# A change to a kernel

A Trainium2 kernel in Tile for eight cores. Each change is traced through the code before it is run; then its result is given, and at the end why.

## The inputs

From the reference program:

~~~python
D_MODEL = 2048
BATCH = 1
SEQ = 256
DEPTH = 2
CHUNK = 64
N_MIXERS = 2
D_FF = 4 * D_MODEL
NORM_EPS = 1e-6
HGRN_EXPAND = 128
HGRN_HEADS = D_MODEL // HGRN_EXPAND
HGRN_DF = HGRN_HEADS * HGRN_EXPAND
HGRN_DV = D_MODEL // HGRN_HEADS
GLA_HEADS = 4
GLA_KEY_DIM = D_MODEL // 2
GLA_VALUE_DIM = D_MODEL
GLA_DK = GLA_KEY_DIM // GLA_HEADS
GLA_DV = GLA_VALUE_DIM // GLA_HEADS
GLA_GATE_RANK = 16
GLA_GATE_NORMALIZER = 16.0
N_HGRN_LAYERS = (DEPTH + 1) // 2
N_GLA_LAYERS = DEPTH // 2
kernel_name = "hybrid_hgrn2_gla_sqrelu_sandwich"
_drawn_inputs = setup_float32
def setup_float32(seed: int = 0) -> dict:
    key = jax.random.key(0)
    ks = jax.random.split(key, 20)
    nrm = lambda k, shape, s: jax.random.normal(k, shape, jnp.float32) * s
    gain = lambda k, shape: 1.0 + 0.02 * jax.random.normal(k, shape, jnp.float32)
    hgrn_in = 3 * HGRN_DF + D_MODEL
    gla_in = 2 * GLA_KEY_DIM + 2 * GLA_VALUE_DIM + GLA_GATE_RANK
    return {
        "x": jax.random.normal(ks[0], (BATCH, SEQ, D_MODEL), jnp.float32),
        "norm_mix_pre": gain(ks[1], (DEPTH, D_MODEL)),
        "norm_mix_post": gain(ks[2], (DEPTH, D_MODEL)),
        "norm_mlp_pre": gain(ks[3], (DEPTH, D_MODEL)),
        "norm_mlp_post": gain(ks[4], (DEPTH, D_MODEL)),
        "hgrn_w_in": nrm(ks[5], (N_HGRN_LAYERS, D_MODEL, hgrn_in), D_MODEL ** -0.5),
        "hgrn_lb_logits": nrm(ks[6], (DEPTH + 1, HGRN_DF), 0.1),
        "hgrn_norm": gain(ks[7], (N_HGRN_LAYERS, HGRN_DV)),
        "hgrn_w_out": nrm(ks[8], (N_HGRN_LAYERS, D_MODEL, D_MODEL), D_MODEL ** -0.5),
        "gla_w_in": nrm(ks[9], (N_GLA_LAYERS, D_MODEL, gla_in), D_MODEL ** -0.5),
        "gla_w_gk": nrm(ks[10], (N_GLA_LAYERS, GLA_GATE_RANK, GLA_KEY_DIM), GLA_GATE_RANK ** -0.5),
        "gla_b_gk": nrm(ks[11], (N_GLA_LAYERS, GLA_KEY_DIM), 0.1),
        "gla_norm": gain(ks[12], (N_GLA_LAYERS, GLA_DV)),
        "gla_w_out": nrm(ks[13], (N_GLA_LAYERS, D_MODEL, D_MODEL), D_MODEL ** -0.5),
        "mlp_w_up": nrm(ks[14], (DEPTH, D_MODEL, D_FF), D_MODEL ** -0.5),
        "mlp_w_down": nrm(ks[15], (DEPTH, D_FF, D_MODEL), D_FF ** -0.5),
    }
def setup_float32(seed=0):
    import zlib
    import numpy as np
    out = dict(_drawn_inputs(seed))
    spreads = {}
    factors = {'norm_mlp_pre': 2.724,
     'norm_mlp_post': 3.076,
     'hgrn_lb_logits': 6.56,
     'gla_norm': 44.984,
     'norm_mix_post': 2.803,
     'hgrn_norm': 2.83,
     'gla_b_gk': 3.546}
    for name, (base, spread) in spreads.items():
        noise = np.random.default_rng([zlib.crc32(name.encode()), seed]).standard_normal(out[name].shape)
        drawn = base * np.exp(spread * noise) if base else spread * noise
        out[name] = __import__('jax').numpy.asarray(drawn.astype(out[name].dtype))
    for name, factor in factors.items():
        out[name] = (out[name] * factor).astype(out[name].dtype)
    return out
def setup_inputs():
    return {k: jnp.asarray(v).astype(jnp.bfloat16) for k, v in setup_float32(0).items()}
~~~

## The kernel

This version passes the check below. Parts that the changes do not touch are left out, as marked.

~~~python
import math
import numpy as np
import ml_dtypes
import concourse.bass as bass
import concourse.tile as tile
from concourse.masks import make_identity
from concourse import mybir
ALL = ("core_a", "core_b", "hbm")
F32 = mybir.dt.float32
BF16 = mybir.dt.bfloat16
A = mybir.AluOpType
ACT = mybir.ActivationFunctionType
ET = mybir.EngineType
D = 2048
KT = 16
KP = 17
EPS = 1e-6
GROUPS = [list(range(8))]
LEVELS = [1, 2, 4, 8, 16, 32, 64]
CLIP = -40.0
def input_shard_spec():
    return {
        "hgrn_lb_logits": (None, ALL),
        "hgrn_w_out": (None, ALL, None),
        "gla_w_gk": (None, None, ("core_a", "core_b")),
        "gla_b_gk": (None, ("core_a", "core_b")),
        "gla_norm": (None, "hbm"),
        "gla_w_out": (None, ALL, None),
        "mlp_w_up": (None, None, ALL),
        "mlp_w_down": (None, ALL, None),
    }
def _masks():
    t = np.arange(128)
    m = np.zeros((128, 7, 64), np.float32)
    for li, s in enumerate(LEVELS):
        odd = t[(t // s) % 2 == 1]
        for c, i in enumerate(odd):
            j = t[(t // (2 * s) == i // (2 * s)) & ((t // s) % 2 == 0)]
            m[j, li, c] = 1.0
    return m.reshape(128, 448).astype(ml_dtypes.bfloat16)
class K:
    pass
def kernel(tc, ins, outs):
    nc = tc.nc
    out = outs[0]
    pid_pool = nc.gpsimd.partition_id()
    import contextlib
    es = contextlib.ExitStack()
    with es:
        P = es.enter_context(tc.sbuf_pool(name="persist", bufs=1))
        W = es.enter_context(tc.tile_pool(name="wts", bufs=1))
        T = es.enter_context(tc.tile_pool(name="tmp", bufs=2))
        PS = es.enter_context(tc.psum_pool(name="psum", bufs=1))
        es.enter_context(tc.manual_schedule(engines={ET.PE, ET.SP}))
        def mm_bank(name="mm"):
            return PS.tile([128, 512], F32, name=name, tag="mm", bufs=4)
        def att_bank(name="att"):
            return PS.tile([128, 512], F32, name=name, tag="att", bufs=3)
        def st_bank(name="st"):
            return PS.tile([128, 512], F32, name=name, tag="st", bufs=1)
        def order(inst, dep):
            info = mybir.DependencyInfo(mybir.DependencyClass.NoSync, mybir.DependencyReason.DATA)
            tc.add_manual_dep(inst.ins, dep.ins.name, info, reason="order")
        zero = P.tile([128, 512], BF16, name="zero")
        nc.vector.memset(zero[:], 0.0)
        def warm(n):
            wb = att_bank("warm")
            for _ in range(n):
                nc.tensor.matmul(wb[:], lhsT=zero[:, 0:128], rhs=zero[:], start=True, stop=True, skip_group_check=True)
# ... lines 70 to 72 left out
        def load_x(hf):
            t = W.tile([128, D], BF16, name=f"xin{hf}", tag=f"dn_{hf}")
            for c in range(4 - 2 * hf):
                w = D // (4 - 2 * hf)
                (nc.scalar if hf == 0 and c >= 2 else nc.sync).dma_start(out=t[:, c * w:(c + 1) * w], in_=x[0, hf * 128:(hf + 1) * 128, c * w:(c + 1) * w])
            xin.append(t)
        load_x(0)
        nc.scalar.preload_act_table_set("natural_log_exp_and_others")
        pid_sp = nc.sync.partition_id()
        identb = P.tile([128, 128], BF16, name="identb")
        make_identity(nc, identb[:])
        nw = P.tile([128, 128], BF16, name="nw")
        misc = P.tile([128, 128], BF16, name="misc")
        nc.vector.memset(misc[:], 0.0)
        keys = ("norm_mix_pre", "norm_mix_post", "norm_mlp_pre", "norm_mlp_post")
        def load_norm(eng, n):
            eng.dma_start(out=nw[n * 32:(n + 1) * 32, :], in_=ins[keys[n]][:, :].rearrange("l (k p) -> (l k) p", p=128))
        load_norm(nc.gpsimd, 0)
        nc.gpsimd.dma_start(out=misc[0:6, :], in_=ins["hgrn_lb_logits"][:, :].rearrange("l (h p) -> (l h) p", p=128))
        nc.gpsimd.dma_start(out=misc[6:7, :], in_=ins["hgrn_norm"][:, :])
        nc.gpsimd.dma_start(out=misc[7:9, :], in_=ins["gla_norm"][:, :].rearrange("o (h p) -> (o h) p", p=128))
        nc.gpsimd.dma_start(out=misc[9:11, :], in_=ins["gla_b_gk"][:, :].rearrange("o (h p) -> (o h) p", p=128))
        for n in range(1, 4):
            load_norm(nc.gpsimd, n)
        masks_d = nc.inline_tensor(_masks(), name="lvl_masks")
        masks = P.tile([128, 448], BF16, name="masks")
        nc.gpsimd.dma_start(out=masks[:], in_=masks_d[:])
        wgk = P.tile([128, 256], BF16, name="wgk")
        nc.vector.memset(wgk[:], 0.0)
        nc.gpsimd.dma_start(out=wgk[0:16, :], in_=ins["gla_w_gk"][0, :, :])
        ident = P.tile([128, 128], F32, name="ident")
        nc.gpsimd.tensor_copy(ident[:], identb[:])
        ones = P.tile([128, 128], F32, name="ones")
        nc.vector.memset(ones[:], 1.0)
        onesb = P.tile([128, 128], BF16, name="onesb")
        nc.vector.memset(onesb[:], 1.0)
        epst = P.tile([128, 1], F32, name="epst")
        nc.vector.memset(epst[:], EPS)
        lne = P.tile([128, 1], F32, name="lne")
        nc.vector.memset(lne[:], math.log(EPS * D / 128))
        c40 = P.tile([128, 1], F32, name="c40")
        nc.vector.memset(c40[:], -CLIP)
        def col_w(wt, base_cols, npieces, name, slot, ncols=256, off=None, L=None):
            ap = wt[0, :, :].rearrange("(k p) f -> p k f", p=128)
            t = W.tile([128, KT, ncols], BF16, name=name, tag=slot)
            step = KT // npieces
            for i in range(npieces):
                src = ap[:, i * step:(i + 1) * step, off if off is not None else bass.ds(base_cols, ncols)]
                if L is None:
                    nc.sync.dma_start(out=t[:, i * step:(i + 1) * step, :], in_=src)
                else:
                    L.add(t[:, i * step:(i + 1) * step, :], src)
            return t
        def after(insts, dep):
            if dep is None:
                return
            info = mybir.DependencyInfo(mybir.DependencyClass.Sync, mybir.DependencyReason.DATA)
            for i in insts:
                tc.add_manual_dep(i.ins, dep.ins.name, info, reason="dma turn")
        wi = ins["hgrn_w_in"]
        w1 = {}
        for key, base in (("f", 2048), ("q", 0), ("g", 6144), ("v", 4096)):
            if key == "g":
                load_x(1)
            w1[key] = col_w(wi, pid_sp * 256 + base, 4 if key in "fq" else 2, f"w1{key}", f"in_{key}")
        class Loads:
            def __init__(self):
                self.q = []
            def add(self, dst, src):
                self.q.append((dst, src))
            def go(self, n, dep=None):
                for dst, src in self.q[:n]:
                    after([nc.sync.dma_start(out=dst, in_=src)], dep)
                self.q = self.q[n:]
        def load_out(L, wt, name):
            t = W.tile([128, 2, D], BF16, name=name, tag="wout")
            L.add(t[:], wt[0, :, :].rearrange("(k p) f -> p k f", p=128))
            return t
        def load_up(L, l):
            tiles = []
            ap = ins["mlp_w_up"][l, :, :].rearrange("(k p) f -> p k f", p=128)
            for j in range(4):
                t = W.tile([128, KT, 256], BF16, name=f"up{l}_{j}", tag=f"up_{j}")
                for h in range(2):
                    L.add(t[:, 8 * h:8 * h + 8, :], ap[:, 8 * h:8 * h + 8, j * 256:(j + 1) * 256])
                tiles.append(t)
            return tiles
        def load_down(L, l):
            tiles = []
            ap = ins["mlp_w_down"][l, :, :].rearrange("(k p) f -> p k f", p=128)
            for j in range(4):
                t = W.tile([128, 8, 512], BF16, name=f"dn{l}_{j}", tag=f"dn_{j}")
                for h in range(2):
                    L.add(t[:, 4 * h:4 * h + 4, :], ap[:, 4 * h:4 * h + 4, j * 512:(j + 1) * 512])
                tiles.append(t)
            return tiles
        WN = P.tile([128, 128], F32, name="WN")
        MS = P.tile([128, 16], F32, name="MS")
        Hs = [P.tile([128, KT, 16], F32, name=f"H{hf}") for hf in range(2)]
        def wn(n, l):
            return WN[:, n * 32 + l * 16:n * 32 + (l + 1) * 16]
        ptm = PS.tile([128, 1024], BF16, name="ptm", tag="st", bufs=1)
        nc.tensor.transpose(ptm[:, 0:32], nw[0:32, :], identb[0:32, 0:32])
        WA = P.tile([128, 32], F32, name="WA")
        with tc.high_priority():
            wa_copy = nc.vector.tensor_copy(WA[:], ptm[:, 0:32])
        def late_consts():
            pt = PS.tile([128, 1024], BF16, name="ptc", tag="st", bufs=1)
            nc.tensor.transpose(pt[:, 128:256], misc[:], identb[:])
            nc.vector.tensor_copy(MS[:], pt[:, 128:144])
            lg = MS[:, 0:6].rearrange("p (l h) -> p h l", h=2)
            nc.vector.tensor_reduce(mx[:], lg, axis=mybir.AxisListType.X, op=A.max)
            nc.vector.tensor_tensor(le[:], lg, mx[:].unsqueeze(2).broadcast_to([128, 2, 3]), op=A.subtract)
            nc.scalar.activation(le[:], le[:], ACT.Exp)
            nc.vector.tensor_reduce(lsum[:], le[:], axis=mybir.AxisListType.X, op=A.add)
            nc.vector.reciprocal(lsum[:], lsum[:])
            nc.vector.tensor_tensor(lb[:], le[:, :, 0], lsum[:], op=A.mult)
            nc.vector.tensor_scalar(oml[:], lb[:], -1.0, 1.0, op0=A.mult, op1=A.add)
        def late_weights():
            pt = PS.tile([128, 1024], BF16, name="ptw", tag="st", bufs=1)
            nc.tensor.transpose(pt[:, 0:128], nw[:], identb[:])
            nc.vector.tensor_copy(WN[:], pt[:, 0:128])
            for l in range(2):
                nc.gpsimd.tensor_tensor(WW[:, l * 16:(l + 1) * 16], wn(1, l), wn(2, l), op=A.mult)
        WW = P.tile([128, 32], F32, name="WW")
        lb = P.tile([128, 2], F32, name="lb")
        oml = P.tile([128, 2], F32, name="oml")
        mx = P.tile([128, 2], F32, name="mx")
        le = P.tile([128, 2, 3], F32, name="le")
        lsum = P.tile([128, 2], F32, name="lsum")
        def power(o, i, scale, p, bias=None):
            l = T.tile([128, 256], F32, name="rsl", tag="rsl")
            n = 1
            for d in i.shape[1:]:
                n *= d
            lv = l[:, 0:n]
            if len(i.shape) == 3:
                lv = lv.rearrange("p (a b) -> p a b", b=i.shape[2])
            nc.scalar.activation(lv, i, ACT.Ln, bias=epst[:] if bias is None else bias, scale=scale)
            return nc.scalar.activation(o, lv, ACT.Exp, scale=p)
        def rsqrt(o, i, scale):
            return power(o, i, scale, -0.5)
        hn0 = []
        def x_norm(hf):
            xt = xin[hf]
            ss = T.tile([128, 4], F32, name=f"xss{hf}")
            jk = W.tile([128, 2048], F32, name=f"xjunk{hf}", tag=f"dn_{2 + hf}")
            s1 = T.tile([128, 1], F32, name=f"xs1{hf}")
            if hf == 0:
                for c in range(4):
                    cs = slice(c * 512, (c + 1) * 512)
                    if c < 2:
                        nc.vector.scalar_tensor_tensor(jk[:, cs], xt[:, cs], 1.0, xt[:, cs], op0=A.mult, op1=A.mult, accum_out=ss[:, c:c + 1])
                    else:
                        nc.scalar.activation(jk[:, cs], xt[:, cs], ACT.Square, accum_out=ss[:, c:c + 1])
                nc.vector.tensor_reduce(s1[:], ss[:], axis=mybir.AxisListType.X, op=A.add)
            else:
                for c in range(2):
                    cs = slice(c * 1024, (c + 1) * 1024)
                    order(nc.scalar.activation(jk[:, cs], xt[:, cs], ACT.Square, accum_out=ss[:, c:c + 1]), ini.sig)
                nc.vector.tensor_tensor(s1[:], ss[:, 0:1], ss[:, 1:2], op=A.add)
            rs = T.tile([128, 1], F32, name=f"xrs{hf}")
            rsqrt(rs[:], s1[:], 1.0 / D)
            dg = T.tile([128, 128], BF16, name="xdiag", tag="xdiag")
            nc.vector.tensor_scalar(dg[:], identb[:], rs[:], None, op0=A.mult)
            ini.rs = rs
            return dg
        def x_rows(dg):
            pb = st_bank("prs")
            nc.tensor.matmul(pb[:, 0:128], lhsT=onesb[:], rhs=dg[:], start=True, stop=True, skip_group_check=True)
            rsB = P.tile([128, 128], F32, name="rsB")
            nc.scalar.activation(rsB[:], pb[:, 0:128], ACT.Copy)
            ini.rsb = rsB[:]
        def x_flip(hf, dg):
            hn = P.tile([128, KP, 128], BF16, name=f"hn0_{hf}")
            for g in range(4):
                pb = mm_bank("ptx")
                for k in range(4):
                    kt = g * 4 + k
                    nc.tensor.matmul(pb[:, k * 128:(k + 1) * 128], lhsT=xin[hf][:, kt * 128:(kt + 1) * 128], rhs=dg[:], start=True, stop=True, skip_group_check=True)
                if g != 1 and (hf == 0 or g < 3):
                    ini.ev = nc.vector.tensor_tensor(hn[:, g * 4:g * 4 + 4, :], pb[:].rearrange("p (k t) -> p k t", t=128), WA[:, g * 4:g * 4 + 4].unsqueeze(2).broadcast_to([128, 4, 128]), op=A.mult)
                else:
                    for k in range(4):
                        kt = g * 4 + k
                        ini.ea = nc.scalar.activation(hn[:, kt, :], pb[:, k * 128:(k + 1) * 128], ACT.Copy, scale=WA[:, kt:kt + 1])
                        if hf == 1:
                            order(ini.ea, ini.sig)
            hn0.append(hn)
        ini = K()
        xs0 = x_norm(0)
        x_flip(0, xs0)
        warm(3)
        sel = P.tile([128, 16], BF16, name="sel")
        nc.gpsimd.tensor_copy(sel[:], identb[:, bass.ds(pid_pool * 16, 16)])
        def own_rows():
            pxo = st_bank("pxo")
            for hf in range(2):
                for kt in range(KT):
                    c = hf * 256 + kt * 16
                    nc.tensor.matmul(pxo[:, c:c + 16], lhsT=xin[hf][:, kt * 128:(kt + 1) * 128], rhs=sel[:], start=True, stop=True, skip_group_check=True)
            for hf in range(2):
                nc.scalar.activation(Hs[hf][:], pxo[:, hf * 256:(hf + 1) * 256].rearrange("p (k t) -> p k t", t=16), ACT.Copy)
        HN = [P.tile([128, 8, KP, 16], BF16, name=f"HN{hf}") for hf in range(2)]
        RECV = [P.tile([128, 8, KP, 16], BF16, name=f"RECV{hf}") for hf in range(2)]
        def all_to_all(hf, send, n=KT):
            dst, src = RECV[hf][:, :, 0:n, :], send[:, :, 0:n, :]
            with tc.collective(replica_groups=GROUPS, shared_outs=[RECV[hf][:]], sems=1, stream=f"a2a{hf}") as cc:
                inc = cc.remote_dma_broadcast_einops(
                    dst.rearrange("p r k t -> p r (k t)"), src.rearrange("p r k t -> p r (k t)"),
                    remote_sem=cc.sems[0], rearrange="R p S f -> S p R f")
                cc.wait_inc(cc.sems[0], inc, acquire=[RECV[hf][:]])
        def all_gather(hf, mine, n=KT):
            with tc.collective(replica_groups=GROUPS, shared_outs=[HN[hf][:]], sems=1, stream=f"ag{hf}") as cc:
                inc = cc.remote_dma_broadcast_einops(
                    HN[hf][:, :, 0:n, :].rearrange("p r k t -> p r (k t)"), mine[:, 0:n, :].rearrange("p k t -> p (k t)"),
                    remote_sem=cc.sems[0], repeat="R p f -> S p R f")
                cc.wait_inc(cc.sems[0], inc, acquire=[HN[hf][:]])
        def proj_T(wt, rhs, c0, ncols, name, pb=None, p0=0):
            pb = pb or mm_bank(name)
            nm = ncols // 128
            for m in range(nm):
                for k in range(KT):
                    nc.tensor.matmul(pb[:, p0 + m * 128:p0 + (m + 1) * 128], lhsT=wt[:, k, c0 + m * 128:c0 + (m + 1) * 128], rhs=rhs(k),
                                     start=(k == 0), stop=(k == KT - 1), skip_group_check=True)
            return pb
        def proj_tok(wt, rhs, ncols, name, hook=None):
            pb = mm_bank(name)
            c0 = 0
            for k in range(KT):
                if hook is not None and k == KT // 2:
                    next(hook)
                nc.tensor.matmul(pb[:, c0:c0 + ncols], lhsT=rhs(k), rhs=wt[:, k, 0:ncols], start=(k == 0), stop=(k == KT - 1), skip_group_check=True)
            return pb
        KQL = [P.tile([128, 7, 2, 128], BF16, name=f"KQL{hf}") for hf in range(2)]
        def scaled(x, rsb):
            xg = T.tile([128, 2, 128], F32, name="xg", tag="xg")
            nc.vector.tensor_tensor(xg[:], x.rearrange("p (e t) -> p e t", t=128), rsb.unsqueeze(1).broadcast_to([128, 2, 128]), op=A.mult)
            return xg[:].rearrange("p e t -> p (e t)")
        def sig_from(x, rsb=None):
            if rsb is not None:
                x = scaled(x, rsb)
            r = T.tile([128, 256], F32, name="xc", tag="xc", bufs=3)
            nc.scalar.activation(r[:], x, ACT.Relu, bias=c40[:])
            e = T.tile([128, 256], F32, name="se", tag="se")
            nc.scalar.activation(e[:], r[:], ACT.Exp, scale=-1.0, bias=c40[:])
            nc.scalar.activation(e[:], e[:], ACT.Ln, bias=1.0)
            s = T.tile([128, 256], F32, name="sg", tag="sg", bufs=2)
            ini.sig = nc.scalar.activation(s[:], e[:], ACT.Exp, scale=-1.0)
            return r, s
        def blk(ap, s, which):
            return ap.rearrange("p h (n e s) -> p h n e s", e=2, s=s)[:, :, :, which, :]
        def new_kq(a):
            a.KQ = T.tile([128, 2, 2, 128], F32, name="kq", tag="kq")
            a.SP = T.tile([128, 2, 2, 128], F32, name="sp", tag="sp")
            nc.gpsimd.memset(a.SP[:, :, 0, :], 1.0)
        def pat(ap, off, dims):
            return bass.AP(ap.tensor, ap.offset + off, [list(ap.ap[0])] + dims)
        def decay_levels(hf, at):
            kq, sp = at.KQ[:], at.SP[:]
            at.KL = KQL[hf]
            at.KQb = T.tile([128, 2, 2, 128], BF16, name="kqb", tag="kqb")
            nc.scalar.activation(at.KQb[:], kq, ACT.Copy)
            first = None
            for li, s in enumerate(LEVELS):
                nb = 64 // s
                two = [[128 + s, 2], [2 * s, nb], [1, s]]
                tot = [[-s, 2], [2 * s, nb], [0, s]]
                for h in range(2):
                    i = nc.vector.tensor_tensor(pat(at.KL[:, li], 128 * h, [[s, 2], [2 * s, nb], [1, s]]), pat(kq, 256 * h, two), pat(sp, 256 * h, two), op=A.mult)
                    first = first or i
                for h in range(2):
                    if s < 64:
                        nc.vector.tensor_tensor(pat(sp, 256 * h, two), pat(sp, 256 * h, two), pat(sp, 256 * h + 128 + 2 * s - 1, tot), op=A.mult)
            at.X = T.tile([128, 2, 128], BF16, name="xlev", tag=f"xlev{hf}", bufs=1)
            c, d = (0, 64) if hf == 0 else (64, 0)
            for h in range(2):
                t = 127 if hf == 0 else 63
                nc.vector.scalar_tensor_tensor(at.X[:, h, c:c + 64], kq[:, h, hf, c:c + 64], sp[:, h, 1, t:t + 1], sp[:, h, hf, c:c + 64], op0=A.mult, op1=A.mult)
            at.xi = nc.vector.tensor_tensor(at.X[:, :, d:d + 64], kq[:, :, hf, d:d + 64], sp[:, :, hf, d:d + 64], op=A.mult)
            return first
        def scores(hf, at, prev, nu):
            at.MG, at.MD, at.MX = [], [], []
            gd = att_bank("gd")
            for u in range(nu):
                g = att_bank("g")
                dts = [u] if nu == 2 else [0, 1]
                for li in range(7):
                    for n, d in enumerate(dts):
                        s = LEVELS[li]
                        kl = at.KL[:, li, d, :] if li else at.KQb[:, d, 0, :]
                        nc.tensor.matmul(g[:, li * 64:(li + 1) * 64], lhsT=kl, rhs=at.KL[:, li, d, :].rearrange("p (n e s) -> p n e s", e=2, s=s)[:, :, 1, :],
                                         start=(n == 0), stop=(n == len(dts) - 1), skip_group_check=True)
                for n, d in enumerate(dts):
                    nc.tensor.matmul(gd[:, u * 128:(u + 1) * 128], lhsT=at.KQb[:, d, 0, :], rhs=at.KQb[:, d, 1, :],
                                     start=(n == 0), stop=(n == len(dts) - 1), skip_group_check=True)
                if hf == 1:
                    for n, d in enumerate(dts):
                        nc.tensor.matmul(gd[:, 256 + u * 128:256 + (u + 1) * 128], lhsT=prev.X[:, d, :], rhs=at.X[:, d, :],
                                         start=(n == 0), stop=(n == len(dts) - 1), skip_group_check=True)
                mg = T.tile([128, 448], BF16, name="mg", tag="mg")
                nc.vector.tensor_tensor(mg[:], g[:, 0:448], masks[:], op=A.mult)
                at.MG.append(mg)
            md = T.tile([128, nu, 128], BF16, name="md", tag="md")
# ... lines 377 to 379 left out
            if hf == 1:
                mxx = T.tile([128, nu, 128], BF16, name="mxx", tag="mxx")
                nc.scalar.activation(mxx[:], gd[:, 256:256 + nu * 128].rearrange("p (u t) -> p u t", u=nu), ACT.Copy)
                at.MX = mxx
        def attn_out(hf, at, prev, nu):
            ob = mm_bank("oT")
            for e in range(2):
# ... lines 387 to 390 left out
                for li, s in enumerate(LEVELS):
                    oo = o.rearrange("p (n e s) -> p n e s", e=2, s=s)[:, :, 1, :]
                    last = hf == 0 and li == 6
                    nc.tensor.matmul(oo, lhsT=vs, rhs=at.MG[u][:, li * 64:(li + 1) * 64].rearrange("p (n s) -> p n s", s=s), start=False, stop=last, skip_group_check=True)
                if hf == 1:
                    nc.tensor.matmul(o, lhsT=prev.v[:, e * 128:(e + 1) * 128], rhs=at.MX[:, u, :], start=False, stop=True, skip_group_check=True)
            return ob
        def evac_v(pb, scale=1.0):
            v = T.tile([128, 256], BF16, name="v", tag="v", bufs=2)
            nc.scalar.activation(v[:], pb[:, 0:256], ACT.Copy, scale=scale)
            return v
        def gate(pb, rsb=None):
            r, s = sig_from(pb[:, 0:256], rsb)
            gs = T.tile([128, 2, 128], F32, name="gs", tag="gs")
            nc.vector.scalar_tensor_tensor(gs[:].rearrange("p e t -> p (e t)"), r[:], -CLIP, s[:], op0=A.subtract, op1=A.mult)
            return gs
        def send_tile(hf):
            return T.tile([128, 8, KP, 16], BF16, name="send", tag=f"send{hf}", bufs=1)
        def evac_send(dst, pbs, b, act=False, mid=None):
            dst = dst.rearrange("p s m t -> p m s t")
            m0 = 0
            for pb, n in pbs:
                src = pb[:, 0:n * 128].rearrange("p (m s t) -> p m s t", m=n, t=16)
                if len(pbs) > 1 and m0 and not act:
                    last = nc.vector.tensor_copy(dst[:, m0:m0 + n], src)
                elif b % 2 == 0 and not act:
                    last = nc.vector.tensor_copy(dst[:, m0:m0 + n], src)
                else:
                    last = nc.scalar.activation(dst[:, m0:m0 + n], src, ACT.Copy)
                m0 += n
            return last
        def send_banks(b, name):
            if b < 3:
                return [(mm_bank(name), 4)]
            return [(mm_bank(name), 3), (att_bank(name), 1)]
        def tile_of(pbs, m):
            pb, m = (pbs[0][0], m) if m < pbs[0][1] else (pbs[1][0], m - pbs[0][1])
            return pb[:, m * 128:(m + 1) * 128]
        def out_proj(send, wt, on, act=False):
            for b in range(4):
                pbs = send_banks(b, "po")
                for m in range(4):
                    for k in range(2):
                        mt = b * 4 + m
                        nc.tensor.matmul(tile_of(pbs, m), lhsT=wt[:, k, mt * 128:(mt + 1) * 128], rhs=on[:, k, :],
                                         start=(k == 0), stop=(k == 1), skip_group_check=True)
                last = evac_send(send[:, :, b * 4:b * 4 + 4, :], pbs, b, act)
            return last
        def col_sums(m):
            sq = T.tile([128, KT, 16], F32, name="sq", tag="sq", bufs=1)
            nc.scalar.activation(sq[:], m, ACT.Square)
            part = T.tile([128, 16], F32, name="part", tag="part")
            nc.vector.tensor_reduce(part[:], sq[:].rearrange("p k t -> p t k"), axis=mybir.AxisListType.X, op=A.add)
            return part
        def all_sums(*parts):
            sb = st_bank("sb")
            for i, p in enumerate(parts):
                nc.tensor.matmul(sb[:, 0:16], lhsT=ones[:], rhs=p, start=(i == 0), stop=(i == len(parts) - 1), skip_group_check=True)
            return sb[:, 0:16]
        def bt(ap):
            return ap.unsqueeze(1).broadcast_to([128, KT, 16])
        def bk(ap):
            return ap.unsqueeze(2).broadcast_to([128, KT, 16])
        def mtile(hf):
            return T.tile([128, KT, 16], F32, name="m", tag=f"m{hf}", bufs=1)
        def wtile(hf, nm):
            return T.tile([128, KT, 16], F32, name=nm, tag="wk", bufs=3)
        def t16(nm):
            return T.tile([128, 16], F32, name=nm, tag=f"t16{nm}")
        def reduce_dve(hf):
            m = mtile(hf)
            nc.vector.tensor_reduce(m[:], RECV[hf][:, :, 0:KT, :].rearrange("p r k t -> p k t r"), axis=mybir.AxisListType.X, op=A.add)
            return m[:]
        def reduce_pe(hf):
            pm = mm_bank("pm")
            for r in range(8):
                nc.tensor.matmul(pm[:, 0:256], lhsT=identb[:], rhs=RECV[hf][:, r, 0:KT, :].rearrange("p k t -> p (k t)"),
                                 start=(r == 0), stop=(r == 7), skip_group_check=True)
            return pm[:, 0:256].rearrange("p (k t) -> p k t", t=16)
        def reduce_gla(hf):
# ... lines 471 to 478 left out
            hs = T.tile([128, 4, 16], F32, name="hs", tag="hs")
            nc.vector.tensor_reduce(hs[:], sb[:, 0:128].rearrange("p (h r t) -> p h t r", r=2, t=16), axis=mybir.AxisListType.X, op=A.add)
            rsh = T.tile([128, 4, 16], F32, name="rsh", tag="rsh")
            rsqrt(rsh[:], hs[:], 1.0 / 512)
            mh = T.tile([128, 4, KT, 16], BF16, name="mh", tag="mh", bufs=1)
# ... lines 484 to 493 left out
        def chain_mix(hf, l, red):
# ... lines 495 to 499 left out
            with tc.high_priority():
# ... lines 501 to 507 left out
                hwa = wtile(hf, "hwa")
                nc.gpsimd.tensor_tensor(hwa[:], Hs[hf][:], bk(wn(2, l)), op=A.mult)
                part = col_sums(m)
                mww = wtile(hf, "mww")
                nc.vector.tensor_tensor(mww[:], m, bk(WW[:, l * 16:(l + 1) * 16]), op=A.mult)
            yield
            with tc.high_priority():
# ... lines 515 to 518 left out
                hw = T.tile([128, KP, 16], BF16, name="hw", tag=f"hw{hf}", bufs=1)
                hwi[hf] = nc.vector.tensor_tensor(hw[:, 0:KT, :], mww[:], hwa[:], op=A.add)
                all_gather(hf, hw)
            mw = wtile(hf, "mw")
            order(nc.vector.tensor_tensor(mw[:], m, bk(wn(1, l)), op=A.mult), hwi[hf])
            nc.vector.tensor_tensor(mw[:], mw[:], bt(rs[:]), op=A.mult)
            nc.vector.tensor_tensor(Hs[hf][:], Hs[hf][:], mw[:], op=A.add)
            part = col_sums(Hs[hf][:])
            yield
# ... lines 528 to 530 left out
            e = T.tile([128, 16], F32, name="e", tag=f"e{hf}", bufs=1)
# ... lines 532 to 550 left out
        def tail_mix(hf, mc):
            nc.vector.tensor_tensor(Hs[hf][:], Hs[hf][:], mc[:], op=A.add)
            hw = T.tile([128, KP, 16], BF16, name="hw", tag=f"hw{hf}", bufs=1)
            nc.vector.tensor_tensor(hw[:, 0:KT, :], Hs[hf][:], bk(wn(0, 1)), op=A.mult)
            sq = T.tile([128, KT, 16], F32, name="sq", tag="sq", bufs=1)
            nc.scalar.activation(sq[:], Hs[hf][:], ACT.Square)
            with nc.allow_low_precision("partial sums"):
                hwi[hf] = nc.vector.tensor_reduce(hw[:, KT, :], sq[:].rearrange("p k t -> p t k"), axis=mybir.AxisListType.X, op=A.add)
            all_gather(hf, hw, KP)
        def mlp_up(hf, up, hooks={}):
            u = T.tile([128, 8, 128], BF16, name="u", tag=f"u{hf}", bufs=1)
            for b in range(2):
# ... lines 563 to 570 left out
                for c in range(2):
                    cs = slice(c * 256, (c + 1) * 256)
                    uo = u[:, b * 4 + 2 * c:b * 4 + 2 * c + 2, :].rearrange("p m t -> p (m t)")
                    r = T.tile([128, 256], F32, name="r", tag=f"r{c}", bufs=1)
                    if b == 0 or c == 0:
                        nc.scalar.activation(r[:], pb[:, cs], ACT.Relu)
                        nc.scalar.activation(uo, r[:], ACT.Square)
                    else:
                        with tc.high_priority():
                            nc.vector.tensor_scalar(r[:], pb[:, cs], 0.0, None, op0=A.max)
                            nc.vector.tensor_tensor(uo, r[:], r[:], op=A.mult)
            return u
        def down_bank(b, dn, u):
            pbs = send_banks(b, "pd")
            for m, k in ([(m, k) for k in range(8) for m in range(4)] if b == 0 else [(m, k) for m in range(4) for k in range(8)]):
                nc.tensor.matmul(tile_of(pbs, m), lhsT=dn[b][:, k, m * 128:(m + 1) * 128], rhs=u[:, k, :],
                                 start=(k == 0 and (b > 0 or m == 0)), stop=(k == 7), skip_group_check=True)
            return pbs
        def mlp_down(hf, dn, u, hooks={}):
            send = send_tile(hf)
            for b in range(4):
                last = evac_send(send[:, :, b * 4:b * 4 + 4, :], down_bank(b, dn, u), b, True)
                if b in hooks:
                    next(hooks[b])
            all_to_all(hf, send)
            return last
        def rhs0(hf):
            return lambda k: hn0[hf][:, k, :]
        def rhsn(hf):
            return lambda k: HN[hf][:, :, k, :]
        HC = hn0
        def rhsc(hf):
            return lambda k: HC[hf][:, k, :]
        at = [K(), K()]
        hg_gain = [MS[:, 6:7], MS[:, 6:7]]
        def proj2(wt, hf, name):
            pb = mm_bank(name)
            ks = [0, 1, 2, 3, 8, 9, 10, 11, 12, 13, 14, 15, 4, 5, 6, 7]
            for k in ks:
                for m in range(2):
                    nc.tensor.matmul(pb[:, m * 128:(m + 1) * 128], lhsT=wt[:, k, m * 128:(m + 1) * 128], rhs=rhs0(hf)(k),
                                     start=(k == 0 and m == 0), stop=(k == ks[-1]), skip_group_check=True)
            return pb
        def hg_f(hf, pf=None):
            new_kq(at[hf])
            pf = pf if pf is not None else proj2(w1["f"], hf, "pf")
            _, s = sig_from(pf[:, 0:256])
            f, k = at[hf].SP[:, :, 1, :], at[hf].KQ[:, :, 0, :]
            for h in range(2):
                nc.vector.tensor_scalar(f[:, h, :], s[:, h * 128:(h + 1) * 128], oml[:, h:h + 1], lb[:, h:h + 1], op0=A.mult, op1=A.add)
            nc.vector.tensor_scalar(k, f, -1.0, 1.0, op0=A.mult, op1=A.add)
        def hg_q(hf, mid=None, pq=None):
            r, s = sig_from((pq if pq is not None else proj2(w1["q"], hf, "pq"))[:, 0:256])
            nc.vector.scalar_tensor_tensor(at[hf].KQ[:, :, 1, :], r[:].rearrange("p (h t) -> p h t", t=128), -CLIP, s[:].rearrange("p (h t) -> p h t", t=128), op0=A.subtract, op1=A.mult)
            if mid is not None:
                mid()
            first = decay_levels(hf, at[hf])
            if hf == 1:
                order(first, at[0].xi)
        def hg_v(hf):
            at[hf].v = evac_v(proj_tok(w1["v"], rhs0(hf), 256, "pv"), ini.rs[:] if hf else 1.0)
        def hg_g(hf, pg=None):
            pg = pg or proj_T(w1["g"], rhs0(hf), 0, 128, "pg")
            at[hf].gs = gate(proj_T(w1["g"], rhs0(hf), 128, 128, "pg", pg, 128), ini.rsb if hf else None)
        def hg_out_a(hf):
            a = at[hf]
            a.ob = attn_out(hf, a, at[0], 2)
            a.osq = T.tile([128, 256], BF16, name="osq", tag="osq")
            nc.scalar.activation(a.osq[:], a.ob[:, 0:256], ACT.Square)
            a.t = T.tile([128, 256], F32, name="ot", tag="ot", bufs=1)
            nc.vector.scalar_tensor_tensor(a.t[:], a.ob[:, 0:256], MS[:, 6:7], a.gs[:].rearrange("p h t -> p (h t)"), op0=A.mult, op1=A.mult)
        def hg_out_b(hf):
            a = at[hf]
            sb = mm_bank("osum")
            nc.tensor.matmul(sb[:, 0:256], lhsT=onesb[:], rhs=a.osq[:], start=True, stop=True)
            rs = T.tile([128, 256], F32, name="ors", tag="ors", bufs=1)
            rsqrt(rs[:], sb[:, 0:256], 1.0 / 128)
            a.on = T.tile([128, 2, 128], BF16, name="on", tag="on")
            nc.vector.tensor_tensor(a.on[:].rearrange("p h t -> p (h t)"), a.t[:], rs[:], op=A.mult)
        def hg_out_c(hf):
            send = send_tile(hf)
            last = out_proj(send, wout1, at[hf].on, hf == 0)
            all_to_all(hf, send)
            return last
        with tc.high_priority():
            pf = proj2(w1["f"], 0, "pf")
            late_consts()
            hg_f(0, pf)
            second = K()
            def second_half():
                x_flip(1, identb)
                dg1 = x_norm(1)
                pf = proj2(w1["f"], 1, "pf")
                at[0].gs = gate(proj_T(w1["g"], rhs0(0), 0, 256, "pg"))
                pq = proj_T(w1["q"], rhs0(1), 0, 128, "pq")
                x_rows(dg1)
                second.pf = scaled(pf[:, 0:256], ini.rsb)
                proj_T(w1["q"], rhs0(1), 128, 128, "pq", pq, 128)
                second.pq = scaled(pq[:, 0:256], ini.rsb)
            hg_q(0, second_half)
        L0 = Loads()
        wout1 = load_out(L0, ins["hgrn_w_out"], "wout1")
        up1 = load_up(L0, 0)
        L0.go(7)
        dn1 = load_down(L0, 0)
        with tc.high_priority():
            scores(0, at[0], at[0], 2)
            hg_v(0)
        hg_f(1, second.pf)
        hg_q(1, None, second.pq)
        late_weights()
        with tc.high_priority():
            hg_out_a(0)
        own_rows()
        with tc.high_priority():
            hg_out_b(0)
        pg = proj_T(w1["g"], rhs0(1), 0, 128, "pg")
        with tc.high_priority():
            last = hg_out_c(0)
        L0.go(3, last)
        with tc.high_priority():
            hg_g(1, pg)
        hg_v(1)
        cA = chain_mix(0, 0, reduce_pe)
        scores(1, at[1], at[0], 2)
        next(cA)
        with tc.high_priority():
            hg_out_a(1)
        next(cA)
        L0.go(1, hwi[0])
        with tc.high_priority():
            hg_out_b(1)
        warm(5)
        L0.go(4, hg_out_c(1))
        cB = chain_mix(1, 0, reduce_dve)
        wg = ins["gla_w_in"]
        w2 = {}
        L1 = Loads()
        w2["r"] = col_w(wg, None, 1, "w2r", "in_r", ncols=16, off=slice(6144, 6160), L=L1)
        for key, base, mul, slot in (("k", 1024, None, "in_f"), ("q", 0, None, "in_q"), ("v", 2048, 256, "in_v"), ("g", 4096, 256, "in_g")):
            off = (pid_sp // 2) * 256 + base if mul is None else pid_sp * 256 + base
            w2[key] = col_w(wg, off, 2, f"w2{key}", slot, L=L1)
        w2r = w2["r"]
        wout2 = load_out(L1, ins["gla_w_out"], "wout2")
        u = [None, None]
        u[0] = mlp_up(0, up1, {0: cA, 1: cB, 5: cB})
        L0.go(2, hwi[1])
        L1.go(3, hwi[1])
        L1.go(4, mlp_down(0, dn1, u[0], {1: cB}))
        cA = chain_mlp(0, 0, reduce_dve, tail_mix)
# ... lines 721 to 725 left out
        at = [K(), K()]
        def gl_k(hf, hook=None):
# ... lines 728 to 730 left out
            nc.tensor.matmul(sb[:, 0:128], lhsT=onesb[:], rhs=HN[hf][:, :, KT, :], start=True, stop=True, skip_group_check=True)
            a.rsx = T.tile([128, 129], F32, name="rsx", tag="rsx")
            a.rsb, a.rsc = a.rsx[:, 0:128], a.rsx[:, 128:129]
            rsqrt(a.rsb, sb[:, 0:128], 1.0 / D)
            pr = att_bank("pr")
            for k in range(KT):
                nc.tensor.matmul(pr[0:16, 0:128], lhsT=w2r[:, k, :], rhs=HN[hf][:, :, k, :], start=(k == 0), stop=(k == KT - 1), skip_group_check=True)
            rT = T.tile([16, 128], BF16, name="rT", tag="rT")
            nc.vector.tensor_tensor(rT[:], pr[0:16, 0:128], a.rsb[0:16, :], op=A.mult)
            pk = proj_T(w2["k"], rhsn(hf), 0, 128, "pk")
            pg = att_bank("pgk")
            for d in range(2):
                nc.tensor.matmul(pg[:, d * 128:(d + 1) * 128], lhsT=wgk[0:16, d * 128:(d + 1) * 128], rhs=rT[:], start=True, stop=True, skip_group_check=True)
            if hook is not None:
                next(hook)
            proj_T(w2["k"], rhsn(hf), 128, 128, "pk", pk, 128)
            xg = T.tile([128, 2, 128], F32, name="xg", tag="xg")
            ab = T.tile([128, 2, 128], F32, name="ab", tag="se")
            for d in range(2):
                nc.scalar.activation(ab[:, d, :], pg[:, d * 128:(d + 1) * 128], ACT.Abs, bias=MS[:, 9 + d:10 + d])
                nc.vector.tensor_scalar(xg[:, d, :], pg[:, d * 128:(d + 1) * 128], MS[:, 9 + d:10 + d], 0.0, op0=A.add, op1=A.min)
            nc.scalar.activation(ab[:], ab[:], ACT.Exp, scale=-1.0)
            nc.scalar.activation(ab[:], ab[:], ACT.Ln, bias=1.0)
            nc.vector.tensor_tensor(xg[:], xg[:], ab[:], op=A.subtract)
            a.fi = nc.scalar.activation(a.SP[:, :, 1, :], xg[:], ACT.Exp, scale=1.0 / 16)
            nc.vector.tensor_tensor(a.KQ[:, :, 0, :], pk[:, 0:256].rearrange("p (h t) -> p h t", t=128), a.rsb.unsqueeze(1).broadcast_to([128, 2, 128]), op=A.mult)
        def gl_q(hf, hook=None):
            a = at[hf]
            if hook is not None:
                next(hook)
            pq = proj_T(w2["q"], rhsn(hf), 0, 128, "pq")
            if hook is not None:
                next(hook)
            proj_T(w2["q"], rhsn(hf), 128, 128, "pq", pq, 128)
            nc.vector.scalar_tensor_tensor(a.KQ[:, :, 1, :], pq[:, 0:256].rearrange("p (h t) -> p h t", t=128), 1.0 / 16, a.rsb.unsqueeze(1).broadcast_to([128, 2, 128]), op0=A.mult, op1=A.mult)
            decay_levels(hf, a)
        def gl_h(hf):
            for k0, k1 in ((16, 17), (0, 4), (4, 8), (8, 12), (12, 16)):
                hc = nc.scalar.activation(HC[hf][:, k0:k1, :].rearrange("p k (r t) -> p k r t", t=16), HN[hf][:, :, k0:k1, :].rearrange("p r k t -> p k r t"), ACT.Copy)
                order(hc, at[hf].fi)
        def gl_c(hf):
            a = at[hf]
            sb = st_bank("sy")
            nc.tensor.matmul(sb[:, 128:129], lhsT=HC[hf][:, KT, :], rhs=onesb[:, 0:1], start=True, stop=True, skip_group_check=True)
            rsqrt(a.rsc, sb[:, 128:129], 1.0 / D)
        def gl_v(hf, hook=None):
            at[hf].v = evac_v(proj_tok(w2["v"], rhsc(hf), 256, "pv", hook), at[hf].rsc)
        def gl_g(hf, pg=None):
            pg = pg or proj_T(w2["g"], rhsn(hf), 0, 128, "pg")
            at[hf].gs = gate(proj_T(w2["g"], rhsn(hf), 128, 128, "pg", pg, 128), at[hf].rsb)
        def gl_attn(hf):
            a = at[hf]
            a.send = send_tile(hf)
            ob = attn_out(hf, a, at[0], 1)
            a.on = T.tile([128, 2, 128], BF16, name="on", tag="on")
            for e in range(2):
                nc.vector.scalar_tensor_tensor(a.on[:, e, :], ob[:, e * 128:(e + 1) * 128], MS[:, 7 + e:8 + e], a.gs[:, e, :], op0=A.mult, op1=A.mult)
            osq = T.tile([128, 256], F32, name="osq", tag="ot", bufs=1)
            nc.scalar.activation(osq[:], ob[:, 0:256], ACT.Square)
            nc.gpsimd.tensor_tensor(a.send[:, :, KT, :], osq[:, 0:128].rearrange("p (s t) -> p s t", t=16),
                                    osq[:, 128:256].rearrange("p (s t) -> p s t", t=16), op=A.add)
        def gl_out(hf):
            last = out_proj(at[hf].send, wout2, at[hf].on)
            all_to_all(hf, at[hf].send, KP)
            return last
        def early():
            gl_k(0); gl_q(0); gl_h(0)
            yield
        L2.go(4)
        L2.go(4, mlp_down(1, dn1, u[1], {1: early()}))
        dn2 = load_down(L2, 1)
        cB = chain_mlp(1, 0, reduce_pe, tail_mix)
        gl_g(0)
# ... lines 804 to 823 left out
        def late():
            with tc.high_priority():
                scores(1, at[1], at[0], 1)
            yield
            with tc.high_priority():
                gl_attn(1)
            yield
            gl_out(1)
            yield
# ... lines 833 to 836 left out
        def tail_out(hf, mc):
            hT = T.tile([128, 2, 16, 8], BF16, name="hT", tag="hT", bufs=1)
            with tc.high_priority():
                nc.vector.tensor_tensor(hT[:].rearrange("p g t j -> p t j g"), Hs[hf][:].rearrange("p (j g) t -> p t j g", g=2), mc[:].rearrange("p (j g) t -> p t j g", g=2), op=A.add)
            yield
            pf = PS.tile([128, 256], BF16, name="pfin", tag="att", bufs=3)
            for g in range(2):
                nc.tensor.transpose(pf[:, g * 128:(g + 1) * 128], hT[:, g].rearrange("p t j -> p (t j)"), identb[:])
            fin = T.tile([128, 2, 128], BF16, name="fin", tag="fin", bufs=1)
            nc.vector.tensor_copy(fin[:].rearrange("p g q -> p (g q)"), pf[:])
            share_out(hf, fin)
        def share_out(hf, fin, n=1):
            for i in range(n):
                ps = slice(i * 128 // n, (i + 1) * 128 // n)
                ob = OUTB[hf][ps]
                with tc.collective(replica_groups=GROUPS, shared_outs=[ob], sems=1, stream=f"fin{hf}{i}") as cc:
                    inc = cc.remote_dma_broadcast_einops(ob, fin[ps].rearrange("p g q -> p (g q)"), remote_sem=cc.sems[0], repeat="R p f -> S p R f")
                    cc.wait_inc(cc.sems[0], inc, acquire=[ob])
                nc.sync.dma_start(out=ov[ps, hf * 8:(hf + 1) * 8, :], in_=ob)
        OUTB = [W.tile([128, 8, 256], BF16, name=f"outb{hf}", tag=f"in_{'fq'[hf]}") for hf in range(2)]
        cA = chain_mlp(0, 1, reduce_dve, tail_out)
        u[1] = mlp_up(1, up2, {0: cB, 1: cA, 5: cA, 7: cA})
        def last_half():
            hf, cut = 1, 12
            HL = wtile(hf, "HL")
            HLv = HL[:].rearrange("p a b -> p (a b)").rearrange("p (g t j) -> p g t j", g=2, j=8)
            nc.gpsimd.tensor_copy(HLv.rearrange("p g t j -> p t j g"), Hs[hf][:].rearrange("p (j g) t -> p t j g", g=2))
            send = send_tile(hf)
            def pieces(t):
                f = t[:].rearrange("p r k t -> p (r k t)")
                n = 128 * cut
                return [f[:, 0:n].rearrange("p (r k t) -> p r k t", r=8, t=16), f[:, n:2048].rearrange("p (r k t) -> p r k t", r=8, t=16)]
            sp, rp = pieces(send), pieces(RECV[hf])
            def swap(i):
                with tc.collective(replica_groups=GROUPS, shared_outs=[rp[i]], sems=1, stream=f"last{i}") as cc:
                    inc = cc.remote_dma_broadcast_einops(rp[i].rearrange("p r k t -> p r (k t)"), sp[i].rearrange("p r k t -> p r (k t)"),
                                                         remote_sem=cc.sems[0], rearrange="R p S f -> S p R f")
                    cc.wait_inc(cc.sems[0], inc, acquire=[rp[i]])
# ... lines 875 to 885 left out
            with tc.high_priority():
                for i, (k0, k1) in enumerate(((0, cut), (cut, KT))):
# ... lines 888 to 894 left out
                    sq = T.tile([128, KT, 16], F32, name="sq", tag=f"sq{i}" if i else "sq", bufs=1)
                    nc.scalar.activation(sq[:, k0:k1, :], mv, ACT.Square)
                    p = T.tile([128, 16], F32, name="part", tag="part")
                    nc.vector.tensor_reduce(p[:], sq[:, k0:k1, :].rearrange("p k t -> p t k"), axis=mybir.AxisListType.X, op=A.add)
                    part.append(p[:])
                    nc.vector.tensor_tensor(mc[:, k0:k1, :], mv, bk(wn(3, 1))[:, k0:k1, :], op=A.mult)
# ... lines 901 to 904 left out
                MT = T.tile([128, 2, 16, 8], BF16, name="hT", tag="hT", bufs=1)
# ... lines 906 to 909 left out
                fin = T.tile([128, 2, 128], BF16, name="fin", tag="fin", bufs=1)
                nc.scalar.activation(fin[:, 0, :], pf[0][:, 0:128], ACT.Copy)
                nc.vector.tensor_copy(fin[:, 1, :], pf[1][:, 0:128])
                share_out(hf, fin, 4)
        last_half()
~~~

## The check

Each version is built for the chip and then run in the instruction-level simulator with its race detector on. The run must end, and the outputs must be finite and agree with the reference within bounds. A version can fail by a data race, a semaphore race, a deadlock, NaN or inf, wrong values, a read of memory that it has not written, or a refusal by the build. The simulator fills memory that was never written with NaN and refuses most reads of bytes that still belong to an earlier tile. Tile gives a tile its slot at its first write; tiles of one tag take their slots in the order in which the code first writes them, while other ready work may be reordered; a deadlock over slots is found when the kernel is built. The race detector takes semaphore waits and drains, with what follows from them, as order. Queue order serves between TensorE's matmuls and transposes, except in the row-tile case below; on another engine it does not order a compute instruction's write after an earlier compute instruction's read, whatever the distance. It also counts as data races, when nothing orders them, two engines on one PSUM bank and 32-partition quadrant, reads included; two matmuls from different row tiles of one tiling mode into one bank and quadrant; and two Pool instructions in which different Q7 cores both read or both write the same 16 partitions, the cores being counted from each operand's start partition. A wait on an engine's compute instruction covers its earlier compute instructions. Most reads of SBUF or PSUM bytes last written under another tensor's name are refused, padding included.

## Change 1, to the kernel above

~~~diff
--- before.py
+++ after.py
@@ -229,8 +229,8 @@
             else:
                 for c in range(2):
                     cs = slice(c * 1024, (c + 1) * 1024)
-                    order(nc.scalar.activation(jk[:, cs], xt[:, cs], ACT.Square, accum_out=ss[:, c:c + 1]), ini.sig)
-                nc.vector.tensor_tensor(s1[:], ss[:, 0:1], ss[:, 1:2], op=A.add)
+                    nc.gpsimd.scalar_tensor_tensor(jk[:, cs], xt[:, cs], 1.0, xt[:, cs], op0=A.mult, op1=A.mult, accum_out=ss[:, c:c + 1])
+                nc.gpsimd.tensor_tensor(s1[:], ss[:, 0:1], ss[:, 1:2], op=A.add)
             rs = T.tile([128, 1], F32, name=f"xrs{hf}")
             rsqrt(rs[:], s1[:], 1.0 / D)
             dg = T.tile([128, 128], BF16, name="xdiag", tag="xdiag")
@@ -328,11 +328,14 @@
             nc.gpsimd.memset(a.SP[:, :, 0, :], 1.0)
         def pat(ap, off, dims):
             return bass.AP(ap.tensor, ap.offset + off, [list(ap.ap[0])] + dims)
+        def bf16_kq(at):
+            nc.scalar.activation(at.KQb[:], at.KQ[:], ACT.Copy)
         def decay_levels(hf, at):
             kq, sp = at.KQ[:], at.SP[:]
             at.KL = KQL[hf]
             at.KQb = T.tile([128, 2, 2, 128], BF16, name="kqb", tag="kqb")
-            nc.scalar.activation(at.KQb[:], kq, ACT.Copy)
+            if hf == 0:
+                bf16_kq(at)
             first = None
             for li, s in enumerate(LEVELS):
                 nb = 64 // s
@@ -661,11 +664,10 @@
                 x_flip(1, identb)
                 dg1 = x_norm(1)
                 pf = proj2(w1["f"], 1, "pf")
-                at[0].gs = gate(proj_T(w1["g"], rhs0(0), 0, 256, "pg"))
-                pq = proj_T(w1["q"], rhs0(1), 0, 128, "pq")
                 x_rows(dg1)
                 second.pf = scaled(pf[:, 0:256], ini.rsb)
-                proj_T(w1["q"], rhs0(1), 128, 128, "pq", pq, 128)
+                at[0].gs = gate(proj_T(w1["g"], rhs0(0), 0, 256, "pg"))
+                pq = proj_T(w1["q"], rhs0(1), 0, 256, "pq")
                 second.pq = scaled(pq[:, 0:256], ini.rsb)
             hg_q(0, second_half)
         L0 = Loads()
@@ -681,6 +683,7 @@
         late_weights()
         with tc.high_priority():
             hg_out_a(0)
+        bf16_kq(at[1])
         own_rows()
         with tc.high_priority():
             hg_out_b(0)
@@ -764,6 +767,8 @@
             proj_T(w2["q"], rhsn(hf), 128, 128, "pq", pq, 128)
             nc.vector.scalar_tensor_tensor(a.KQ[:, :, 1, :], pq[:, 0:256].rearrange("p (h t) -> p h t", t=128), 1.0 / 16, a.rsb.unsqueeze(1).broadcast_to([128, 2, 128]), op0=A.mult, op1=A.mult)
             decay_levels(hf, a)
+            if hf == 1:
+                bf16_kq(a)
         def gl_h(hf):
             for k0, k1 in ((16, 17), (0, 4), (4, 8), (8, 12), (12, 16)):
                 hc = nc.scalar.activation(HC[hf][:, k0:k1, :].rearrange("p k (r t) -> p k r t", t=16), HN[hf][:, :, k0:k1, :].rearrange("p r k t -> p k r t"), ACT.Copy)
~~~

### Trace

1. The diff, hunk by hunk.
- x_norm, `hf == 1`: two ACT Square instructions with `accum_out`, ordered after `ini.sig`, become Pool `scalar_tensor_tensor` with `accum_out`. The sum into `s1` moves from DVE to Pool. Buffers: `jk` (tag dn_3), `xin[1]` (tag dn_1), `ss`, `s1`.
- decay_levels and the new `bf16_kq`: the ACT copy KQ to KQb stays in place for hf 0 and leaves for hf 1. Tag kqb, two slots.
- second_half: `x_rows(dg1)` and `second.pf` move ahead of the gate projection, and the two halves of pq merge. Tags mm, st, xg, xc, se, sg.
- after `hg_out_a(0)`: `bf16_kq(at[1])`.
- gl_q: `bf16_kq(a)` after `decay_levels` when hf is 1.

2. Pool operands in x_norm. For c = 0 the instruction reads `xt[:, 0:1024]`, bf16 in SBUF, writes `jk[:, 0:1024]`, fp32 in SBUF, and accumulates into `ss[:, 0:1]`. For c = 1 these are columns 1024:2048 and `ss[:, 1:2]`. No operand is in PSUM, which is the memory the Trainium skill's GPSIMD reference denies to Pool. Shapes agree: [128, 1024] in, [128, 1024] out, [128, 1] accumulated. `jk` is 2048 × 4 = 8192 bytes per partition, equal to a dn tile of 8 × 512 × 2, so tag dn_3 does not grow.

3. Is `accum_out` legal on Pool? The passing hf 0 branch uses the same call, with the same dtypes and scalar 1.0, on nc.vector only. The Trainium skill describes accumulator outputs for VectorE and ScalarE, and does not say whether a Pool scalar_tensor_tensor has one. No printed line refuses it and none proves it accepted. This stays the open risk, with refusal by the build as its form; it cannot be turned into a finding from these lines.

4. Do the Pool instructions race with one another? Both multiplies and the add start at partition 0 and cover 128, so each Q7 core touches the same sixteen partitions in all three. The add reads `ss[:, 0:1]` and `ss[:, 1:2]`, written by earlier Pool instructions; these are tile accesses, tracked as read after write, so a semaphore wait is generated. The two multiplies write disjoint columns of jk and of ss. `ss` has four columns, but for hf 1 only 0 and 1 are read, both written, so no unwritten byte enters the sum.

5. What went with the removed `order(..., ini.sig)`? It was a NoSync edge on ACT, placing the squares behind the sigmoid. A Pool instruction needs no such place, and the data dependency on the xin[1] DMAs is tracked. `ini.sig` still exists for `order(ini.ea, ini.sig)` in x_flip. `rsqrt(rs[:], s1[:], ...)` on ACT now depends on Pool, then DVE forms dg from rs. Later dn_3 weight loads wait for jk's release, whose accessors are now the two Pool writes. No removed edge carried data.

6. Does the new PE order close a cycle? PE is manually ordered, so its program order is fixed: 16 matmuls of `x_flip(1, identb)`, then pf, then the `x_rows` matmul, then pg, then pq. The matmul of x_rows waits for dg1, which needs Pool (xin[1]), ACT (rsqrt) and DVE (diagonal). None of those needs pg or pq. `second.pf` needs pf and rsB, both earlier than pg. The gate chain needs only pg. So every arrow points backward in PE order.

7. Bank slots, by hand. mm has four slots. Before the middle come pf(0) and pq(0), both read by Relu in their sig_from. Then ptx 0..3, pf(1), pg, pq(1) allocate in turn. ptx 0 and 2 leave through DVE, ptx 1 and 3 through ACT behind hg_q(0)'s sigmoid, which needs pq(0) only. pf(1) leaves through `scaled` after rsB; pg through Relu; pq through `scaled`. No holder waits for a later allocation. The single st slot: ptc is released by the MS copy in late_consts, then prs by the rsB ACT copy. Order unchanged there.

8. Temporary slots. xg has two: pf first, pq second, as before, since gate with rsb None makes no xg. xc, se and sg keep their sequence: q(0), gate(0), then hg_f(1). hg_q(0)'s product from r and s is written before `mid()`, so its tiles are released without help from second_half. At `pq`, one 256-column proj_T call makes m = 0 and m = 1, each with start at k = 0 and complete over 16 k; the second group's start comes after the first group closed, so clearing bits loses nothing.

9. Is KQb written before its readers for hf 1 in the first layer? The handle is made in hg_q(1), bytes claimed at the first write in `bf16_kq(at[1])`. The readers, `lhsT=kl` with `at.KQb[:, d, 0, :]` at li 0 and the gd matmuls, are in `scores(1, at[1], at[0], 2)`, written later than `hg_out_a(0)`. decay_levels itself never reads KQb. Its source `at.KQ` is written in both halves by hg_f(1) and hg_q(1) earlier; decay_levels updates sp only, so a later copy reads the same kq values. hg_out_a(0) has parts left out in attn_out; its visible operands are MG, MX and v, not at[1].KQb.

10. Slot order for kqb: first writes are HGRN hf 0, HGRN hf 1, GLA hf 0, GLA hf 1, two slots. GLA hf 0 needs scores(0) of HGRN done; GLA hf 1 needs scores(1) of HGRN. Both are written before. kq: HGRN hf 1's slot is held slightly longer by the copy, which needs nothing from GLA.

11. GLA: inside gl_q(1) the copy follows decay_levels directly, and late() calls `scores(1, at[1], at[0], 1)`. The line calling gl_q(1) is left out; KQb is bound and written within gl_q itself, so any caller that has at.KL has both. `bf16_kq`'s parameter `at` shadows the outer list, so the attribute accesses take a K object. hf 0 still copies inside decay_levels through the `if hf == 0` line.

12. Weighing. Ordering, slots and first writes all close: KQb by the copy before scores(1), and the PE order by dependencies that all point backward. The riskiest new access is the Pool write of `ss` through `accum_out`; its bytes and order are sound by the tracked read in the Pool add, but acceptance of that operand on Pool is unsupported either way. If there is a fault, it should be a refusal by the build. The forecast is a pass, held with limited confidence.

Verdict before the run: it passes the check (chance of passing: 57 in 100).

### Result

The version was refused by the build.

~~~text
ValueError: I-384: Engine Pool is invalid for TensorScalarPtr instruction. Must be DVE. A scalar_tensor_tensor runs only on the Vector engine (DVE), and the compiler refuses the program. Use nc.vector.scalar_tensor_tensor
~~~

## Trying a fix

Step 3 of the trace left this open: whether Pool takes `scalar_tensor_tensor` with `accum_out`. I-384 answers that the instruction itself, named TensorScalarPtr, runs only on DVE. The two `nc.gpsimd.scalar_tensor_tensor` calls, c = 0 and 1 under `hf == 1`, are its only Pool uses in the printed lines.

~~~diff
--- before.py
+++ after.py
@@ -230,5 +230,6 @@
                 for c in range(2):
                     cs = slice(c * 1024, (c + 1) * 1024)
-                    nc.gpsimd.scalar_tensor_tensor(jk[:, cs], xt[:, cs], 1.0, xt[:, cs], op0=A.mult, op1=A.mult, accum_out=ss[:, c:c + 1])
+                    nc.gpsimd.tensor_tensor(jk[:, cs], xt[:, cs], xt[:, cs], op=A.mult)
+                    nc.vector.tensor_reduce(ss[:, c:c + 1], jk[:, cs], axis=mybir.AxisListType.X, op=A.add)
                 nc.gpsimd.tensor_tensor(s1[:], ss[:, 0:1], ss[:, 1:2], op=A.add)
             rs = T.tile([128, 1], F32, name=f"xrs{hf}")
~~~

Pool already runs `tensor_tensor` elsewhere, and DVE already reduces along X, so both halves use accepted forms. The squares stay off ACT. Tracked dependencies carry `jk` from Pool to DVE and `ss` back to the Pool add; all start at partition 0, and no tile or slot is added. The remaining risk is a hidden fault in the delayed `KQb` copy or the new PE order, whose slots and dependencies close on recount. Chance of passing: 85 in 100.

The patched version passed the check.

The run confirms that the build takes the Pool `tensor_tensor` and the DVE `tensor_reduce`, and that the rest of change 1 passes with them; it was not run on a chip. The patch cures the fault for the check and keeps the squares off ACT. It gives up the fused `accum_out`: DVE now sums `jk` in two added instructions. No other printed Pool call needs mending.

## Why change 1 failed

The deciding rule comes from the message alone: a `scalar_tensor_tensor` runs only on the Vector engine. It concerns the pairing of instruction and engine, not memory, shape or the accumulator output. Before the change these lines were protected because every printed `scalar_tensor_tensor` was an `nc.vector` call, the `hf == 0` branch of `x_norm` included, and the `hf == 1` branch used `nc.scalar.activation` with `ACT.Square`.

On a chip. The build refuses this version, so no program exists and nothing reaches a chip.

The trace in hindsight. Step 3 asked "Is `accum_out` legal on Pool?", which narrowed the question to the accumulator; the instruction itself was refused. Step 2 had tested memory and shapes only. Step 3 did note that the passing branch calls it "on nc.vector only", and step 12 named refusal by the build as the likely form of any fault, yet forecast a pass.

The printed code gave a strong hint, though not the rule: before the change the printed `nc.gpsimd` calls are only `memset`, `tensor_copy`, `tensor_tensor`, DMA starts and the partition id, while every printed `scalar_tensor_tensor` sits on `nc.vector`, those in `hg_q` and `gl_q` included. This first printed Pool use of the instruction deserved more weight than the slot and order checks of steps 5 to 11. The refused build tested none of those, but the patched version keeps the new PE order and the later `KQb` copies and passed with them. It has no Pool write of `ss`, so what step 12 says of that write's bytes and order was not run.

To carry over. When a change moves an instruction to another engine, check that the instruction itself exists there before its operands and ordering; a `scalar_tensor_tensor` moved from another engine to Pool is refused by the build, which accepts it on the Vector engine only.
